# A change to a kernel

A Trainium2 kernel in raw Bass. Each change is traced through the code before it is run; then its result is given, and at the end why.

## The inputs

From the reference program:

~~~python
D_MODEL = 1024
BATCH = 1
SEQ = 512
DEPTH = 1
DEC_BATCH = 8
DEC_SEQ = 8
PAST_LEN = 2048
PAGE_SIZE = 128
N_HEADS = 8
HEAD_DIM = 128
HD_ATT = N_HEADS * HEAD_DIM
ATT_SCALE = HEAD_DIM ** -0.5
N_IDX_HEADS = 8
IDX_DIM = 64
IDX_SCALE = IDX_DIM ** -0.5 * N_IDX_HEADS ** -0.5
TOPK_MAX = 256
Q_BLOCK = 32
N_BUCKETS = 32
MAX_DISTANCE = 128
CHUNK = 128
SG_GROUPS = 8
SG_GROUP_DIM = 128
D_SG = SG_GROUPS * SG_GROUP_DIM
D_FF = 2816
CONV_W = 3
EPS = 1e-6
IN_SPLIT_SIZES = (HD_ATT, HD_ATT, HD_ATT, N_IDX_HEADS * IDX_DIM, N_IDX_HEADS, IDX_DIM, D_SG, D_SG, D_MODEL, D_MODEL)
W_IN_COLS = sum(IN_SPLIT_SIZES)
kernel_name = 'hybrid_dsa_gmlp_convffn_step'
_drawn_inputs = setup_inputs
def setup_inputs(seed: int = 0) -> dict:
    key = jax.random.key(seed)
    ks = jax.random.split(key, 24)
    f32 = jnp.float32
    n_pages = PAST_LEN // PAGE_SIZE
    n_used = DEC_BATCH * n_pages
    n_phys = n_used + n_used // 4
    def nrm(k, shape, scale=1.0):
        return jax.random.normal(k, shape, f32) * scale
    page_table = jax.random.permutation(ks[6], n_phys)[:n_used].reshape(DEC_BATCH, n_pages).astype(jnp.int32)
    return {
        'x_prompt': nrm(ks[0], (BATCH, SEQ, D_MODEL)),
        'x_sample': nrm(ks[1], (DEC_BATCH, DEC_SEQ, D_MODEL)),
        'cache_k': nrm(ks[2], (DEPTH, n_phys, PAGE_SIZE, N_HEADS, HEAD_DIM)),
        'cache_v': nrm(ks[3], (DEPTH, n_phys, PAGE_SIZE, N_HEADS, HEAD_DIM)),
        'cache_idx_k': nrm(ks[4], (DEPTH, n_phys, PAGE_SIZE, IDX_DIM)),
        'state_ffn_conv': nrm(ks[5], (DEPTH, DEC_BATCH, CONV_W - 1, 2 * D_FF)),
        'page_table': page_table,
        'rel_bias': nrm(ks[7], (N_BUCKETS, N_HEADS), 0.5),
        'norm_mix_g': 1.0 + nrm(ks[8], (DEPTH, D_MODEL), 0.05),
        'w_in': nrm(ks[9], (DEPTH, D_MODEL, W_IN_COLS), D_MODEL ** -0.5),
        'sg_norm_g': 1.0 + nrm(ks[10], (DEPTH, D_SG), 0.05),
        'sg_w_s': nrm(ks[11], (DEPTH, SG_GROUPS, CHUNK, CHUNK), CHUNK ** -0.5),
        'sg_b': 1.0 + nrm(ks[12], (DEPTH, SG_GROUPS, CHUNK), 0.05),
        'w_branch_a': nrm(ks[13], (DEPTH, HD_ATT, D_MODEL), HD_ATT ** -0.5),
        'w_branch_b': nrm(ks[14], (DEPTH, D_SG, D_MODEL), D_SG ** -0.5),
        'w_out': nrm(ks[15], (DEPTH, D_MODEL, D_MODEL), D_MODEL ** -0.5),
        'norm_ffn_g': 1.0 + nrm(ks[16], (DEPTH, D_MODEL), 0.05),
        'w_up': nrm(ks[17], (DEPTH, D_MODEL, 2 * D_FF), D_MODEL ** -0.5),
        'ffn_conv_w': nrm(ks[18], (DEPTH, CONV_W, 2 * D_FF), CONV_W ** -0.5),
        'ffn_conv_b': nrm(ks[19], (DEPTH, 2 * D_FF), 0.01),
        'w_down': nrm(ks[20], (DEPTH, D_FF, D_MODEL), D_FF ** -0.5),
        'norm_final_g': 1.0 + nrm(ks[21], (D_MODEL,), 0.05),
    }
def setup_inputs(seed=0):
    import zlib
    import numpy as np
    out = dict(_drawn_inputs(seed))
    spreads = {}
    factors = {'sg_b': 3.138, 'ffn_conv_b': 8.0}
    for name, (base, spread) in spreads.items():
        noise = np.random.default_rng([zlib.crc32(name.encode()), seed]).standard_normal(out[name].shape)
        drawn = base * np.exp(spread * noise) if base else spread * noise
        out[name] = jnp.asarray(drawn.astype(out[name].dtype))
    for name, factor in factors.items():
        out[name] = (out[name] * factor).astype(out[name].dtype)
    return out
~~~

## The kernel

This version passes the check below. Parts that the changes do not touch are left out, as marked.

~~~python
import math
from contextlib import ExitStack
import numpy as np
import concourse.bass as bass
from concourse import mybir
F32 = mybir.dt.float32
F32R = mybir.dt.float32r
I32 = mybir.dt.int32
ALU = mybir.AluOpType
ACT = mybir.ActivationFunctionType
AX_X = mybir.AxisListType.X
P = 128
D = 1024
KT = D // P
TP = 512
NB_, NS = 8, 8
TS = NB_ * NS
T = TP + TS
HALF = T // 2
R = 5
H, HD = 8, 128
IDX = 64
PAGE, NPAGES = 128, 16
PAST = PAGE * NPAGES
NKEY = PAST + NS
NPG = NPAGES + 1
NCOL = NPG * PAGE
HKEY = PAST // 2 + NS
FF = 2816
FB = FF // P
TOPK_P, TOPK_S = 128, 256
EPS = 1e-6
ATT_SCALE = HD ** -0.5
IDX_SCALE = IDX ** -0.5 * 8 ** -0.5
NEG = -float(2 ** 120)
MARK = -3.4028234663852886e38
ARENA = 16512
BIASW = 384
COL = dict(q=0, k=1024, v=2048, iq=3072, iw=3584, ik=3592, su=3656, sv=4680, ga=5704, gb=6728)
SP_OFF = [0, 128, 384, 768]
SP_COLS = 1280
_CONST = [('ident', 128), ('newcausal', 8), ('newblock', 64), ('caus', 128), ('bd', 64), ('rep', 64),
          ('swap', 128), ('dup', 128), ('selp', 512), ('selT', 256), ('hmask', 8), ('bucket', BIASW), ('lane', 8)]
KEPT = 6
# ... lines 45 to 48 left out
NCONST = _at
NKEPT = sum(w for _, w in _CONST[:KEPT])
def shape_constants():
    c = np.zeros((P, NCONST), np.float32)
    def put(name, a):
        o, w = COFF[name]
        a = np.asarray(a, np.float32).reshape(a.shape[0], -1)
        c[:a.shape[0], o:o + w] = a
# ... lines 57 to 74 left out
    put('newcausal', np.where(t[None, :] <= np.tile(t, 2 * NB_)[:, None], 0.0, NEG))
    b = np.repeat(np.arange(NB_), NS)
    put('newblock', np.tile(np.where(b[:, None] == b[None, :], 0.0, NEG), (2, 1)))
# ... lines 78 to 80 left out
    put('rep', (t[:, None] == np.tile(t, NB_)[None, :]).astype(np.float32))
# ... lines 82 to 87 left out
    put('lane', np.tile(2 * (i % 32)[:, None], (1, 8)))
    return c
def hybrid_kernel(nc, x_prompt, x_sample, cache_k, cache_v, cache_idx_k, state_ffn_conv, page_table, rel_bias,
# ... lines 91 to 95 left out
    bias_scr = nc.dram_tensor("bias_scratch", (P, H, BIASW), F32, kind="Internal").ap()
    mask_scr = nc.dram_tensor("mask_scratch", (TS, NCOL), F32, kind="Internal").ap()
    sv_scr = nc.dram_tensor("sv_scratch", (R, P, D), F32, kind="Internal").ap()
    side_scr = {k: nc.dram_tensor(f"{k}_scratch", (P, KT, T), F32, kind="Internal").ap() for k in ('ga', 'gb', 'su')}
    x_scr = [nc.dram_tensor(f"x_scratch{i}", (P, KT, T), F32, kind="Internal").ap() for i in range(2)]
    class Singles:
        def __init__(self, banks):
            self.banks, self.fills, self.slots = banks, 0, {}
        def add(self, *name):
            self.slots[name] = (self.fills, self.fills % self.banks, self.fills // self.banks)
            self.fills += 1
    class Pairs:
        def __init__(self):
            self.uses, self.at, self.slots = [0, 0], 0, {}
        def add(self, *name, at=None):
            at = self.at if at is None else at
            self.slots[name] = (at, self.uses[at])
            self.uses[at] += 1
            self.at = 1 - at
    single, pair = Singles(4), Pairs()
    def rows(*cs):
        return [('sv', c, r) for c in cs for r in range(R)]
    side = ([('ga', c) for c in range(8)] + [('gb', c) for c in range(4)] + rows(0, 1)
            + [('gb', c) for c in range(4, 8)] + [('su', c) for c in range(6)] + rows(2, 3)
            + [('su', c) for c in range(6, 8)])
    side_at, todo = {}, list(side)
    def steps(tile):
        return KT if tile[0] == 'sv' else 2 * KT
# ... lines 124 to 128 left out
    def quota(place):
        if place[0] == 'V':
            return 2 if place[3] % (4 if place[1] == 0 else 2) == 1 else 1
        if place[0] == 'K':
            return 4 + place[3]
        return {'start': 32, 'softmax': 16, 'end': 16}[place[0]]
# ... lines 135 to 173 left out
    single.add('s1n')
    pair.add('ssn', at=0)
    for c in range(8):
        pair.add('k', c)
    for r in range(R):
        for q in range(2):
            single.add('kt', r, q)
    for c in range(4):
        for r in range(R):
            pair.add('v', c, r)
    for r in range(4):
        single.add('pl', 0, r)
    for h in range(H + 1):
        if h < H:
            if h + 1 < H:
                for r in range(4):
                    single.add('pl', h + 1, r)
        if h:
            single.add('pv', h - 1)
        if h < H:
            for r in range(4):
                single.add('pt', h, r)
    for place in places:
        for tile, first, _ in part_at[place]:
            if first == 0:
                pair.add(*tile)
    for G in range(2):
        single.add('kl', G, NPAGES)
# ... lines 202 to 210 left out
    for c in range(8):
        pair.add('wa', c)
    single.add('w', 0)
    single.add('w', 1)
# ... lines 215 to 237 left out
    NW, NH = 3, 2
    chunks, slot_value, chunk_list = {}, [0] * NW, []
    def add_chunk(name, loads, last_tile):
        n = len(chunk_list)
        slot_value[n % NW] += 16 * loads
        chunks[name] = (n, slot_value[n % NW])
        chunk_list.append((name, last_tile))
# ... lines 245 to 263 left out
    DOWN = [(0, 0), (1, 0), (0, 1), (1, 1)] + [(c, kh) for c in range(2, 8) for kh in range(2)]
# ... lines 265 to 267 left out
    with ctx:
        def at(name, off, words, dt=F32, rows=P):
            return nc.alloc_sbuf_tensor_at(name, [rows, words], dt, offset=ARENA + 4 * off)
        def blocks(a, n):
            return a.rearrange("p (n c) -> p n c", n=n)
        BLK = KT * T
# ... lines 274 to 288 left out
        ST = at("ST", o_st, 120)
        VT = at("VT", o_vt, 200)
        ones = at("ones", o_ones, P)
        PTAB = at("PTAB", o_ptab, NB_ * NPAGES, I32, 1)
        CST = at("CST", o_cst, NCONST)
        NBr = blocks(at("NBr", o_nbr, 272)[:, :], 2)
        W = [at(f"W{i}", o_w + 2048 * i, 2048) for i in range(NW)]
        WL = [at(f"WL{i}", o_w + 2048 * i, 2048, F32R) for i in range(NW)]
        WH = [at(f"WH{i}", o_wh + 2048 * i, 2048, F32R) for i in range(NH)]
        R1 = at("R1", o_r1, 9728)
        R2 = at("R2", o_r2, 4608)
        SR = at("SR", o_sr, NCOL)
        R3 = at("R3", o_r3, 7424)
        RB = at("RB", o_rb, 2048)
        IKWT = blocks(at("IKWT", o_ikw, 360)[:, :], 5)
        IWS = blocks(at("IWS", o_ikw + 360, 40)[:, :], 5)
        KROW = at("KROW", o_ikw + 400, 32, I32)
        PROW = at("PROW", o_rb, 32, I32)
        class Act:
            def __init__(self, name, hi, lo, n=KT):
                self.whole = blocks(at(name, lo, n * T)[:, :], n)
                self.hi = blocks(at(name + "_hi", hi, n * T, F32R)[:, :], n)
                self.lo = blocks(at(name + "_lo", lo, n * T, F32R)[:, :], n)
            def hi_block(self, k):
                return self.hi[:, k, :]
            def lo_block(self, k):
                return self.lo[:, k, :]
            def whole_block(self, k):
                return self.whole[:, k, :]
# ... lines 318 to 322 left out
        GAT = blocks(at("GAT", o_xl, BLK)[:, :], KT)
        GBT = blocks(at("GBT", o_xh, BLK)[:, :], KT)
# ... lines 325 to 327 left out
        SQ = [blocks(at(f"SQ{i}", o, BLK)[:, :], KT) for i, o in enumerate((o_xh, o_r1, o_x))]
        YN = SQ[2]
        xT = [xT0, xT1, xT2]
        oaT, obT, mT = oa.whole, ob.whole, mg.whole
        NG = 18
        GA = [[at(f"G{i}{s}", o, 2 * T * n, d) for i, (o, n) in enumerate(((o_r1, NG), (o_xh, FB - NG)))]
              for s, d in (("", F32), ("_hilo", F32R))]
        o_conv = o_r1 + 2 * T * NG
        CV = at("CV", o_conv, 4752)
        RSF = at("RSF", o_conv + 4752, T)
        STH = at("STH", o_tmp, 1496)
        STG = at("STG", o_tmp, 2 * T)
        KNEW = blocks(STG[:, 128:640], H)
        stage = [STG[:, T * i:T * i + T] for i in range(2)]
        def gated(f, part):
            g, i = (0, f) if f < NG else (1, f - NG)
            return GA[1][g][:, 2 * T * i + T * part:2 * T * i + T * part + T]
        def gated_whole(f):
            g, i = (0, f) if f < NG else (1, f - NG)
            return GA[0][g][:, 2 * T * i + T:2 * T * i + 2 * T]
        def const(name, rows=P):
            o, w = COFF[name]
            return CST[0:rows, o:o + w]
        ident = const('ident')
        XL = blocks(R1[:, 0:5120], 5)
        BV = blocks(R1[:, 5120:8192], H)
        RBB = blocks(R1[0:32, 8192:9216], H)
        VR = blocks(R1[:, 9216:9472], 2)
        RBT = R1[0:32, 9472:9480]
        iqT = blocks(R2[:, 0:2304], 4)
        IKW = R2[:, 2304:2880]
        IKPAD = blocks(R2[:, 2880:3904], 2)
        MS = R3[:, 0:SP_COLS]
        IQB = blocks(R3[:, 1280:1792], 4)
        IQSW = blocks(R3[:, 1792:2048], 4)
        IKN = [R3[:, 2048 + 512 * i:2560 + 512 * i].rearrange("p (j a d) -> p j a d", j=4, a=2) for i in range(4)]
        IKT = [R3[:, 4096 + 512 * i:4608 + 512 * i] for i in range(2)]
        RL = [R3[:, 5120 + 512 * i:5632 + 512 * i] for i in range(2)]
        RL2 = [R3[:, 6144 + 512 * i:6656 + 512 * i] for i in range(2)]
        SWM = blocks(R3[:, 7168:7424], 4)
        IKNEW = blocks(ST[:, 0:32], 4)
        RLN = ST[:, 32:64]
        TMP32 = blocks(ST[:, 64:96], 4)
        IWC = ST[:, 96:100]
        MAX8P = ST[:, 100:108]
        M8 = ST[TS:P, 16:24]
        EDGE, ABOVE, EQUAL, ALLOWED, SECOND = (ST[:, i:i + 1] for i in range(5))
        RS = [SR[:, 0:T], RSF[:, :], RSF[:, :]]
        S, S1 = SR[:, 0:HKEY], SR[:, NCOL - HKEY:NCOL]
        MASK = SR[:, 0:NCOL - 1024]
        BEST, OTHER = STG[:, 640:896], STG[:, 896:1152]
        BT = blocks(RB[:, 0:2048], H)
        qT = blocks(R2[:, :], H)
        V = blocks(R1[:, 0:4096], 4)
        kT = blocks(R1[:, 4096:8704], H)
        Vn = R1[:, 8704:9728]
        MB = R3[:, 1280:2560]
        L = [R3[:, 2560 + 1280 * i:3840 + 1280 * i] for i in range(2)]
        PT = blocks(R3[:, 5120:7168], 4)
        KO = [R3[:, 5120 + 1024 * i:6144 + 1024 * i] for i in range(2)]
        ring = [R1[:, 1024 * i:1024 * i + 1024] for i in range(8)]
        LS = blocks(R2[:, 0:2 * NCOL], 2)
        OS = [blocks(R2[:, 256 * i:256 * i + 256], 2) for i in range(2)]
        MG = SR
        QN = blocks(R1[:, 8192:8704], H)
        NBd = [R2[:, 4352:4608], at("NBd1", o_ikw, 256)[:, :]]
        PTs = R3[:, 0:2 * NCOL].rearrange("p (g k c) -> p g k c", g=2, k=NPG)
        QB = R3[:, 4352:6400].rearrange("p (g h j c) -> p g h j c", g=2, h=H, j=4)
        kTn = blocks(R3[:, 6400:7424], H)
        KH = [R1[:, 2048 * i:2048 * i + 2048] for i in range(4)]
        KTB = [blocks(a, 2) for a in (RB[:, 0:2048], R3[:, 0:2048], R3[:, 2048:4096])]
        SV = blocks(R1[:, 4608:9728], 5)
        SG = R3[:, 0:1024]
        SB = blocks(R3[:, 1024:2048], 8)
        WS = blocks(R3[:, 2048:3072], 8)
        WT = blocks(R3[:, 3072:4096], 8)
        BD = blocks(R3[0:TS, 4096:4608], 8)
        TMPS = [SR[:, 576 * i:576 * i + 576] for i in range(2)]
        JUNK = SR[:, 1152:2176]
        HPb = [[CV[:, 594 * (2 * i + k):594 * (2 * i + k) + 594] for k in range(2)] for i in range(2)]
        CB = [[CV[:, 2376 + 592 * (2 * i + k):2968 + 592 * (2 * i + k)] for k in range(2)] for i in range(2)]
        SRAW = blocks(R1[:, 5760:6528], 6)
        STT_ = STH[:, 0:704]
        HCP = STH[:, 704:792]
        HCS = STH[:, 792:1496]
        CO = blocks(RB[:, 0:896], 7)
        YO = blocks(R1[:, 0:1024 * R], R)
        MX = [ST[:, 24 + 16 * i:28 + 16 * i] for i in range(2)]
        NM = [ST[:, 28 + 16 * i:32 + 16 * i] for i in range(2)]
        SU = [ST[:, 32 + 16 * i:36 + 16 * i] for i in range(2)]
        RC = [ST[:, 36 + 16 * i:40 + 16 * i] for i in range(2)]
        SS = ST[:, 60:65]
        PEAKS = blocks(ST[:, 112:118], 2)
        PS = ctx.enter_context(nc.psum_tensor("PS", [P, 8, 512], F32))
        sems = {}
        def S_(name):
            if name not in sems:
                sems[name] = ctx.enter_context(nc.semaphore(name))
            return sems[name]
# ... lines 427 to 435 left out
        def bank(*n):
            return PS[:, 4 + single.slots[n][1], :]
        def pbank(*n):
            return PS[:, 2 * pair.slots[n][0]:2 * pair.slots[n][0] + 2, :]
        def ptile(*n):
            return pbank(*n)[:, :, 0:HALF]
        def halves(a):
            return a.rearrange("p (a t) -> p a t", a=2)
        def filled(e, *n):
            if n in single.slots:
                e.wait_ge(single_filled, single.slots[n][0] + 1)
            else:
                at, use = pair.slots[n]
                e.wait_ge(pair_filled[at], use + 1)
        def drained(e, *n):
            if n in single.slots:
                e.wait_ge(single_drained[single.slots[n][1]], single.slots[n][2] + 1)
            else:
                at, use = pair.slots[n]
                e.wait_ge(pair_drained[at], use + 1)
        def claim(e, *n):
            if n in single.slots:
                _, k, use = single.slots[n]
                if use:
                    e.wait_ge(single_drained[k], use)
            else:
                k, use = pair.slots[n]
                if use:
                    e.wait_ge(pair_drained[k], use)
        def drains(*n):
            return single_drained[single.slots[n][1]] if n in single.slots else pair_drained[pair.slots[n][0]]
        def width(r):
            return P if r < 4 else TS
        def chunk_used(e, n):
            name, last_tile = chunk_list[n]
            if name[0] == 'dn' and name[2] == 0:
                e.wait_ge(S_("down_halves"), name[1] + 1)
            else:
                filled(e, *last_tile)
        def key_freed(e, G, n):
            if n >= 4:
                e.wait_ge(S_("k_transposed"), 32 * G + n - 3)
            elif G:
                e.wait_ge(S_("v_pages_used"), 64 * G - 6 + 2 * n)
            elif n == 2:
                filled(e, 'pv', H - 1)
                e.wait_ge(S_("v_stored"), 32)
        def page_freed(e, G, n):
            if n < 8:
                e.wait_ge(S_("k_transposed"), 32 * G + 29 + n // 2)
            else:
                e.wait_ge(S_("v_pages_used"), 64 * G + n - 7)
        def next_chunk(tile):
            n = chunk_of(tile)
            return chunk_list[n + NW][0] if chunk_list[n][1] == tile else None
        def chunk_of(tile):
            return chunks[(tile[0], tile[1])][0] if tile[0] == 'sv' else chunks[(tile[0], tile[1] // 2)][0]
        def chunk_words(name):
            return {'ikw': 72 * KT, 'dn': 11 * P}.get(name[0], 256 * KT)
        POOL_SPLITS = ('k', 'v')
# ... lines 496 to 500 left out
        def split_low(e, *name):
            n, c = chunks[name][0], chunk_words(name)
            e.wait_ge(S_("high_ready"), n + 1)
            e.tensor_tensor(WL[n % NW][:, 0:c], W[n % NW][:, 0:c], WH[n % NH][:, 0:c].bitcast(F32),
                            ALU.subtract).then_inc(low_count[name][0], 1)
        def down_splits(c):
            return (4 + c,) if c < 2 else (2 * c + 2, 2 * c + 3) if c < 7 else ()
# ... lines 508 to 522 left out
            def after(*tile):
                for n in first.get(tile, ()):
                    if n + 1 < len(chunk_list):
                        split(*chunk_list[n + 1][0])
            return after
        def page_id(e, b, kp):
            return e.value_load(PTAB[0:1, b * NPAGES + kp:b * NPAGES + kp + 1], min_val=0, max_val=n_phys - 1)
        def idx_pages(e, s, a):
            kc, p = s // 4, s % 4
            for j in range(4):
                v = page_id(e, 2 * p + a, 4 * kc + j)
                e.dma_start(IKN[s % 4][:, j, a, :], cache_idx_k[0, bass.ds(v, 1), :, :].rearrange("o p d -> (o p) d"))\
                    .then_inc(idx_in[a][s % 4], 16)
        def load_page(e, G, n):
            page_freed(e, G, n)
            v = page_id(e, 4 * G + n // 16, n % 16)
            e.dma_start(ring[(n + 4) % 8], cache_v[0, bass.ds(v, 1)].rearrange("o p h d -> (o p) (h d)"))\
                .then_inc(page_in[n % 8], 16)
        def load_keys(e, G, n):
            key_freed(e, G, n)
            kp, a = n // 2, n % 2
            e.indirect_dma_start(out=KH[(n + 2) % 4], out_offset=None,
                                 in_=cache_k[0].rearrange("n (k r) h d -> (n k) (r h d)", r=2),
                                 in_offset=bass.IndirectOffsetOnAxis(ap=KROW[:, 16 * G + kp:16 * G + kp + 1], axis=0),
                                 element_offset=2 * D * a).then_inc(key_in[n % 4], 16)
# ... lines 548 to 611 left out
            def side_loads(*place):
                for tile in side_at.get(place, ()):
                    name = next_chunk(tile)
                    if name:
                        load_chunk(name)
# ... lines 617 to 692 left out
        def _(pool):
            steps = [0]
            def link(ins):
                steps[0] += 1
                ins.then_inc(S_("pool_step"), 1)
                pool.wait_ge(S_("pool_step"), steps[0])
# ... lines 699 to 754 left out
            def bias_mask(h):
                for r in range(4):
                    if h:
                        drained(pool, 'pl', h - 1, r)
                    o = SP_OFF[r] + P * (r - 1)
                    if r > 1:
                        pool.tensor_scalar(MB[:, SP_OFF[r]:o], MS[:, SP_OFF[r]:o], BT[:, h, 0:1], None, ALU.add)
                    if r == 0:
                        last = pool.tensor_tensor(MB[:, 0:128], MS[:, 0:128], BT[:, h, 128:256], ALU.add)
                    else:
                        last = pool.tensor_tensor(MB[:, o:o + 256], MS[:, o:o + 256], BT[:, h, :], ALU.add)
                    last.then_inc(S_("bias_mask_ready"), 1)
# ... lines 767 to 777 left out
            pool.wait_ge(S_("k_stored1"), 32)
            filled(pool, 'pl', H - 1, 3)
            link(pool.tensor_copy(KNEW, kT[:, :, TP:T]))
            link(pool.tensor_copy(QN, qT[:, :, TP:T]))
            load_keys(pool, 0, 0)
            load_keys(pool, 0, 1)
            filled(pool, 'pv', H - 1)
            drained(pool, 'pv', H - 1)
            pool.memset(QB, 0.0).then_inc(S_("queries_cleared"), 1)
            load_keys(pool, 0, 2)
            load_keys(pool, 0, 3)
# ... lines 789 to 820 left out
            def squares_sum(i):
                for k in range(1, 7):
                    pool.wait_ge(S_("squares_act"), (0, 4, 12)[i] + k + 1)
                    pool.tensor_tensor(SQ[i][:, 0, :], SQ[i][:, 0, :], SQ[i][:, k, :], ALU.add)\
                        .then_inc(S_("squares_summed"), 1)
                    pool.wait_ge(S_("squares_summed"), 6 * i - 6 + k)
# ... lines 827 to 854 left out
        def _(pe):
            def done(ins, *n):
                ins.then_inc(single_filled if n in single.slots else pair_filled[pair.slots[n][0]], 1)
            def split(name, width, nk=KT):
                n = chunks[name][0]
                pe.wait_ge(*low_count[name])
                return (blocks(WH[n % NH][:, 0:nk * width], nk), blocks(WL[n % NW][:, 0:nk * width], nk))
            def products(out, wts, cols, x, k, n, tokens, first, last):
                hi, lo = wts
                pe.matmul(out, hi[:, k, cols], x.hi_block(n)[:, tokens], start=first, stop=False)
                pe.matmul(out, hi[:, k, cols], x.lo_block(n)[:, tokens], start=False, stop=False)
                return pe.matmul(out, lo[:, k, cols], x.hi_block(n)[:, tokens], start=False, stop=last)
            def project3(name, wts, cols, x, ready=None):
                claim(pe, *name)
                m = cols.stop - cols.start
                for a in range(2):
                    for k in range(KT):
                        if ready and a == 0:
                            ready(k)
                        last = products(ptile(*name)[0:m, a, :], wts, cols, x, k, k,
                                        slice(HALF * a, HALF * a + HALF), k == 0, k == KT - 1)
                done(last, *name)
            def column(c):
                return slice(P * (c % 2), P * (c % 2) + P)
            def rms_sum(i, k):
# ... lines 880 to 885 left out
                for a in range(2):
# ... lines 887 to 890 left out
                    if k == KT - 1:
                        done(last, 'rms', i, a)
            def row_tile(kind, c, r, first=0, last=KT):
                hi, lo = split((kind, c), 256)
                if first == 0:
                    claim(pe, kind, c, r)
                out, t = pbank(kind, c, r)[0:width(r), 0, 0:256], slice(P * r, P * r + width(r))
                for k in range(first, last):
                    pe.matmul(out, xn1.hi_block(k)[:, t], hi[:, k, :], start=(k == 0), stop=False)
                    pe.matmul(out, xn1.hi_block(k)[:, t], lo[:, k, :], start=False, stop=False)
                    end = pe.matmul(out, xn1.lo_block(k)[:, t], hi[:, k, :], start=False, stop=(k == KT - 1))
                if last == KT:
                    done(end, kind, c, r)
            def column_tile(kind, c, first=0, last=2 * KT):
                wts = split((kind, c // 2), 256)
                if first == 0:
                    claim(pe, kind, c)
                for n in range(first, last):
                    a, k = n // KT, n % KT
                    end = products(ptile(kind, c)[:, a, :], wts, column(c), xn1, k, k,
                                   slice(HALF * a, HALF * a + HALF), k == 0, k == KT - 1)
                if last == 2 * KT:
                    done(end, kind, c)
            def side_parts(*place):
                for tile, first, last in part_at[place]:
                    (row_tile if tile[0] == 'sv' else column_tile)(*tile, first, last)
            pe.wait_ge(S_("ident_in"), 16)
            for r in range(R):
                pe.wait_ge(S_(f"x_in{r}"), 16)
# ... lines 920 to 1021 left out
            def prompt_logits(h):
                for r in range(4):
                    claim(pe, 'pl', h, r)
                    done(pe.matmul(bank('pl', h, r)[:, 0:P * (r + 1)], qT[:, h, P * r:P * r + P],
                                   kT[:, h, 0:P * (r + 1)], start=True, stop=True), 'pl', h, r)
            for c in range(4):
                if c == 3:
                    prompt_logits(0)
                for r in range(R):
                    row_tile('v', c, r)
            drained(pe, 'v', 3, 4)
            for h in range(H + 1):
                if h < H:
                    if h + 1 < H:
                        prompt_logits(h + 1)
                if h:
                    drained(pe, 'pt', h - 1, 3)
                    claim(pe, 'pv', h - 1)
                    for s in range(4):
                        last = pe.matmul(bank('pv', h - 1)[:, P * s:TP], V[:, s, HD * (h - 1):HD * h],
                                         PT[:, s, P * s:TP], start=(s == 0), stop=(s == 3), skip_group_check=True)
                    done(last, 'pv', h - 1)
                if h < H:
                    for r in range(4):
                        pe.wait_ge(S_("probs_ready"), 4 * h + r + 1)
                        claim(pe, 'pt', h, r)
                        for s in range(r + 1):
                            last = pe.transpose(bank('pt', h, r)[:, P * s:P * s + P],
                                                L[h % 2][:, SP_OFF[r] + P * s:SP_OFF[r] + P * s + P], ident)
                        done(last, 'pt', h, r)
            side_parts('start')
            for G in range(2):
                if G == 0:
# ... lines 1055 to 1204 left out
        def _(act):
            def split_high(*name):
                n, value = chunks[name]
                act.wait_ge(weights_in[n % NW], value)
                if n >= NH:
                    chunk_used(act, n - NH)
                c = chunk_words(name)
                act.activation(WH[n % NH][:, 0:c], W[n % NW][:, 0:c], ACT.Copy).then_inc(S_("high_ready"), 1)
            def square(i, kind, c):
                if kind:
                    drained(act, kind, c)
                act.activation(SQ[i][:, c, :], xT[i][:, c, :], ACT.Square).then_inc(S_("squares_act"), 1)
            def root(i):
                drained(act, 'rms', i, 0)
                drained(act, 'rms', i, 1)
                act.activation(RS[i], RS[i], ACT.Sqrt).then_inc(S_("rms_root"), 1)
            def high(x, k, ready, value, signal):
                act.wait_ge(S_(ready), value)
                act.activation(x.hi_block(k), x.whole_block(k), ACT.Copy).then_inc(S_(signal), 1)
            after = split_after(split_high)
            def side_tile(*tile):
# ... lines 1226 to 1241 left out
            def sides(*place):
                for tile in side_at.get(place, ()):
                    side_tile(*tile)
            def query(c):
                after('q', c)
                filled(act, 'q', c)
                act.activation(halves(qT[:, c, :]), ptile('q', c), ACT.Copy, scale=ATT_SCALE).then_inc(drains('q', c), 1)
            for r in range(R):
                filled(act, 'x', r, 0)
                act.activation(xT0[:, 0:4, P * r:P * r + width(r)], blocks(bank('x', r, 0), 4)[:, :, 0:width(r)],
                               ACT.Copy).then_inc(drains('x', r, 0), 1)
            drained(act, 'x', R - 1, 0)
            for k in range(4):
# ... lines 1255 to 1257 left out
            for h in range(H):
                filled(act, 'bias', h)
                act.activation(BV[:, h, :], bank('bias', h)[:, 0:BIASW], ACT.Copy).then_inc(drains('bias', h), 1)
            for k in range(KT):
                high(xn1, k, "xn_whole", k + 1, "xn_high")
            for m in range(4):
                after('iq', m)
                filled(act, 'iq', m)
                act.activation(halves(iqT[:, m, :]), ptile('iq', m), ACT.Copy).then_inc(drains('iq', m), 1)
            after('ikw')
            filled(act, 'ikw')
            act.activation(halves(IKW[0:72, :]), ptile('ikw')[0:72], ACT.Copy).then_inc(drains('ikw'), 1)
            k = 0
            for r in range(1, 4):
# ... lines 1272 to 1278 left out
            for s in range(18):
                if s < 16:
                    filled(act, 't', s)
                    if s >= 2:
                        filled(act, 's1', s - 2)
                    act.activation(IKT[s % 2], bank('t', s), ACT.Copy).then_inc(drains('t', s), 1)
                if 1 <= s < 17:
                    filled(act, 's1', s - 1)
# ... lines 1287 to 1292 left out
                    act.activation(RL2[(s - 1) % 2], bank('s1', s - 1), ACT.Relu).then_inc(drains('s1', s - 1), 1)
                if s % 2 == 1 and s < 16:
                    query(s // 2)
            filled(act, 's1n')
            act.activation(RLN, bank('s1n')[:, 0:32], ACT.Relu).then_inc(drains('s1n'), 1)
            act.wait_ge(S_("bias_out"), 16)
            for c in range(8):
                after('k', c)
                filled(act, 'k', c)
                act.activation(halves(kT[:, c, :]), ptile('k', c), ACT.Copy).then_inc(drains('k', c), 1)
            for r in range(R):
                for q in range(2):
                    filled(act, 'kt', r, q)
                    if r >= 2 and q == 0:
                        act.wait_ge(S_(f"k_stored{r % 2}"), 16 * (r // 2))
                    act.activation(KO[r % 2][0:width(r), 512 * q:512 * q + 512], bank('kt', r, q)[0:width(r)],
                                   ACT.Copy).then_inc(drains('kt', r, q), 1)
            def prompt_exp(h):
                act.wait_ge(S_("max_ready"), h + 1)
                for r in range(4):
                    n, o = P * (r + 1), SP_OFF[r]
                    last = act.activation(L[h % 2][:, o:o + n], L[h % 2][:, o:o + n], ACT.Exp,
                                          bias=NM[h % 2][:, r:r + 1], accum_out=SU[h % 2][:, r:r + 1])
                last.then_inc(S_("exp_done"), 1)
            for c in range(4):
# ... lines 1318 to 1322 left out
                if c == 3:
                    after('v', 3, 0)
                    prompt_exp(0)
                for r in range(R):
                    if c < 3:
                        after('v', c, r)
                    filled(act, 'v', c, r)
                    dst = V[:, r, 256 * c:256 * c + 256] if r < 4 else Vn[0:TS, 256 * c:256 * c + 256]
                    act.activation(dst, pbank('v', c, r)[0:width(r), 0, 0:256], ACT.Copy).then_inc(drains('v', c, r), 1)
            for h in range(H + 1):
                if h:
                    filled(act, 'pv', h - 1)
                    if h == 1:
                        act.wait_ge(S_("x_out"), 16)
                    act.activation(oaT[:, h - 1, 0:TP], bank('pv', h - 1), ACT.Copy).then_inc(drains('pv', h - 1), 1)
                if h < H:
                    if h == 0:
                        act.wait_ge(S_("k_stored0"), 48)
                        act.wait_ge(S_("k_stored1"), 32)
                    for r in range(4):
                        filled(act, 'pt', h, r)
                        act.activation(PT[:, 0:r + 1, P * r:P * r + P], blocks(bank('pt', h, r), 4)[:, 0:r + 1, :],
                                       ACT.Copy).then_inc(drains('pt', h, r), 1)
                    if h + 1 < H:
                        prompt_exp(h + 1)
            act.wait_ge(S_("queries_cleared"), 1)
            for G in range(2):
                for bb in range(4):
                    for j in range(4):
                        t = TP + 32 * G + 8 * bb
                        last = act.activation(QB[32 * bb:32 * bb + 32, G, :, j, 8 * bb:8 * bb + 8],
                                              qT[32 * j:32 * j + 32, :, t:t + 8], ACT.Copy)
            last.then_inc(S_("sample_queries"), 1)
            act.wait_ge(S_("sample_mask"), 1)
            act.dma_start(mask_scr[:, 0:1024], MASK[0:TS, 0:1024]).then_inc(S_("mask_out"), 16)
            act.dma_start(mask_scr[:, 1024:NCOL], MASK[TS:P, :]).then_inc(S_("mask_out"), 16)
# ... lines 1359 to 1387 left out
            for g in range(8):
                act.activation(oa.hi_block(g), oa.whole_block(g), ACT.Copy).then_inc(S_("oa_high"), 1)
            sides('end')
            after('wa', 0)
# ... lines 1392 to 1412 left out
            def gated_high(f):
                act.wait_ge(S_("act_whole"), f + 1)
                act.activation(gated(f, 0), gated_whole(f), ACT.Copy).then_inc(S_("act_high"), 1)
            for f in range(FB):
                for k in range(2):
# ... lines 1418 to 1451 left out
        def _(dve):
            steps = [0]
            def link(ins):
                steps[0] += 1
                ins.then_inc(S_("dve_step"), 1)
                dve.wait_ge(S_("dve_step"), steps[0])
            def low(x, k, ready, value, signal):
                dve.wait_ge(S_(ready), value)
                dve.tensor_tensor(x.lo_block(k), x.whole_block(k), x.hi_block(k).bitcast(F32), ALU.subtract)\
                    .then_inc(S_(signal), 1)
            after = split_after(lambda *name: split_low(dve, *name) if name[0] not in POOL_SPLITS else None)
            def squares_low():
                for k in range(4, 8):
                    dve.tensor_tensor(SQ[0][:, k, :], xT0[:, k, :], xT0[:, k, :], ALU.mult)\
                        .then_inc(S_("squares_dve"), 1)
# ... lines 1467 to 1473 left out
                def whole(k):
                    dst = YN if i == 2 else (xn1, xn2)[i].whole
                    dve.scalar_tensor_tensor(dst[:, k, :], xT[i][:, k, :], VT[:, gcol + k:gcol + k + 1], RS[i],
                                             ALU.mult, ALU.mult).then_inc(S_("xn_whole"), 1)
# ... lines 1478 to 1525 left out
            def prompt_best(r):
                n, o = P * (r + 1), SP_OFF[r]
                for k in range(TOPK_P // 8):
                    link(dve.max(MAX8P, MS[:, o:o + n]))
                    link(dve.match_replace(MS[:, o:o + n], MAX8P, MS[:, o:o + n], MARK))
                dve.tensor_scalar(MS[:, o:o + n], MS[:, o:o + n], MARK, NEG, ALU.not_equal, ALU.mult)\
                    .then_inc(S_("prompt_mask"), 1)
# ... lines 1533 to 1565 left out
            for i in range(TOPK_S // 8):
# ... lines 1567 to 1570 left out
                else:
                    dve.max(eight, rest).then_inc(S_("best_lists"), 1)
            def sample_mask():
                both = STG[:, 640:1152]
                dve.wait_ge(S_("other_lists"), 32)
                link(dve.tensor_tensor(S1[:, 0:TOPK_S], BEST, backwards(OTHER), ALU.max))
                link(dve.tensor_reduce(EDGE, S1[:, 0:TOPK_S], AX_X, ALU.min))
                link(dve.tensor_scalar(S1[:, 0:2 * TOPK_S], both, EDGE, 0.0, ALU.is_gt, ALU.add, accum_out=ABOVE))
                link(dve.tensor_scalar(S1[:, 0:TOPK_S], OTHER, EDGE, 0.0, ALU.is_equal, ALU.add, accum_out=EQUAL))
                link(dve.scalar_tensor_tensor(ALLOWED, EQUAL, SECOND, ABOVE, ALU.mult, ALU.add))
                link(dve.tensor_scalar(ALLOWED, ALLOWED, -1.0, float(TOPK_S), ALU.mult, ALU.add))
                link(dve.tensor_scalar(S1, S, EDGE, None, ALU.is_equal))
                link(dve.tensor_tensor_scan(S1, S1, S, 0.0, ALU.add, ALU.bypass))
                link(dve.tensor_scalar(S1, S1, ALLOWED, None, ALU.is_le))
                link(dve.scalar_tensor_tensor(S1, S, EDGE, S1, ALU.is_equal, ALU.mult))
                link(dve.scalar_tensor_tensor(S1, S, EDGE, S1, ALU.is_gt, ALU.add))
                link(dve.tensor_scalar(M8, S1[TS:P, 1024:HKEY], 0.0, NEG, ALU.is_equal, ALU.mult))
                link(dve.tensor_scalar(MASK[:, 0:1024], S1[:, 0:1024], 0.0, NEG, ALU.is_equal, ALU.mult))
                dve.memset(MASK[TS:P, 1024 + TS:], NEG)
                dve.tensor_tensor(MASK[TS:P, 1024:1024 + TS].rearrange("p (b t) -> p b t", b=8),
                                  const('newblock')[TS:P, :].rearrange("p (b t) -> p b t", b=8),
                                  M8[:, None, :].broadcast_to([TS, 8, 8]), ALU.add).then_inc(S_("sample_mask"), 1)
            def prompt_max(h):
                for r in range(4):
                    n, o = P * (r + 1), SP_OFF[r]
                    dve.wait_ge(S_("bias_mask_ready"), 4 * h + r + 1)
                    filled(dve, 'pl', h, r)
                    dve.tensor_tensor_reduce(out=L[h % 2][:, o:o + n], in0=bank('pl', h, r)[:, 0:n], in1=MB[:, o:o + n],
                                             scale=1.0, scalar=MARK, op0=ALU.add, op1=ALU.max,
                                             accum_out=MX[h % 2][:, r:r + 1]).then_inc(drains('pl', h, r), 1)
                drained(dve, 'pl', h, 3)
                dve.tensor_scalar(NM[h % 2], MX[h % 2], -1.0, None, ALU.mult).then_inc(S_("max_ready"), 1)
            prompt_max(0)
            sample_mask()
            for h in range(H):
                dve.wait_ge(S_("exp_done"), h + 1)
                link(dve.reciprocal(RC[h % 2], SU[h % 2]))
# ... lines 1608 to 1615 left out
            def splits(*place):
                for tile in side_at.get(place, ()):
                    after(*tile)
            splits('start')
            for G in range(2):
                def logits(kp):
                    filled(dve, 'kl', G, kp)
                    for g in range(2):
                        out, mask = LS[:, g, P * kp:P * kp + P], MG[:, P * kp:P * kp + P]
                        here = bank('kl', G, kp)[:, P * g:P * g + P]
                        if kp >= NPAGES - 1:
                            mask = out
                        if kp < NPAGES:
                            out, here, mask = by_rest(out), blocks(here, 4), by_rest(mask)
                        last = dve.scalar_tensor_tensor(out, here, NBr[:, g, 0:1], mask, ALU.add, ALU.add)
                    last.then_inc(drains('kl', G, kp), 1)
                def transposed(kp):
                    for a in range(2):
                        n = 2 * kp + a
                        dve.wait_ge(key_in[n % 4], 16 * (8 * G + n // 4 + 1))
                        if n in (1, 2):
                            if G == 0:
                                filled(dve, 'pv', H - 1)
                            else:
                                filled(dve, 'o', 0, 3)
                        if n >= 3:
                            if n % 2 == 0:
                                filled(dve, 'kl', G, (n - 3) // 2)
                            else:
                                dve.wait_ge(S_("k_half_used"), 16 * G + (n - 3) // 2 + 1)
                        elif G and n == 0:
                            filled(dve, 'kl', 0, NPAGES - 1)
                        dve.transpose(KTB[n % 3], blocks(KH[(n + 2) % 4], 2))\
# ... lines 1649 to 1670 left out
                link(dve.tensor_reduce(MX[0][:, 0:2], PEAKS, AX_X, ALU.max))
                dve.tensor_scalar(NM[0][:, 0:2], MX[0][:, 0:2], -1.0, None, ALU.mult).then_inc(S_("sample_max"), 1)
                splits('softmax', G)
                dve.wait_ge(S_("sample_exp"), 2 * G + 2)
# ... lines 1675 to 1752 left out
            def residual(kind, x, back, c):
                filled(dve, kind, c)
                dve.wait_ge(S_(back), 16)
                dve.tensor_tensor(halves(x[:, c, :]), halves(x[:, c, :]), ptile(kind, c), ALU.add)\
                    .then_inc(drains(kind, c), 1)
# ... lines 1758 to 1767 left out
            def gated_low(f):
                dve.wait_ge(S_("act_high"), f + 1)
                dve.tensor_tensor(gated(f, 1), gated_whole(f), gated(f, 0).bitcast(F32), ALU.subtract)\
                    .then_inc(S_("act_ready"), 1)
            for f in range(FB):
# ... lines 1773 to 1785 left out
                dve.tensor_tensor(a[:, 0:TP], cg[:, 0:TP], cv[:, 0:TP], ALU.mult)
                dve.tensor_tensor(blocks(a[:, TP:T], 8), window(cg), window(cv), ALU.mult).then_inc(S_("act_whole"), 1)
                if f:
                    gated_low(f - 1)
# ... lines 1790 to 1811 left out
def backwards(a):
    n = a.shape[-1]
    return bass.AP(a.tensor, a.offset + n - 1, [a.ap[0], [-1, n]])
def by_rest(a):
    return a.rearrange("p (k r) -> p r k", r=4)
def window(c):
    return bass.AP(c.tensor, c.offset + 514, [c.ap[0], [10, 8], [1, 8]])
_INS = ['x_prompt', 'x_sample', 'cache_k', 'cache_v', 'cache_idx_k', 'state_ffn_conv', 'page_table', 'rel_bias',
        'norm_mix_g', 'w_in', 'sg_norm_g', 'sg_w_s', 'sg_b', 'w_branch_a', 'w_branch_b', 'w_out', 'norm_ffn_g',
        'w_up', 'ffn_conv_w', 'ffn_conv_b', 'w_down', 'norm_final_g']
_OUTS = [(1, TP, D), (NB_, NS, D), (1, 1, TP, H, HD), (1, 1, TP, H, HD), (1, 1, TP, IDX), (1, 1, 2, 2 * FF),
         (1, NB_, NS, H, HD), (1, NB_, NS, H, HD), (1, NB_, NS, IDX), (1, NB_, 2, 2 * FF), (1, NB_, NS, D)]
def kernel(**inputs):
# ... lines 1825 to 1828 left out
    for name in _INS:
        a = np.ascontiguousarray(inputs[name])
        arrays[f"in_{name}"] = a
        args.append(nc.dram_tensor(f"in_{name}", a.shape, mybir.dt.from_np(a.dtype), kind="ExternalInput").ap())
    c = shape_constants()
    arrays["in_consts"] = c
    args.append(nc.dram_tensor("in_consts", c.shape, F32, kind="ExternalInput").ap())
    for i, shape in enumerate(_OUTS):
        args.append(nc.dram_tensor(f"out_{i}", shape, F32, kind="ExternalOutput").ap())
# ... lines 1838 to 1841 left out
~~~

## The check

Each version is built for the chip and then run in the instruction-level simulator with its race detector on. The run must end, and the outputs must be finite and agree with the reference within bounds. A version can fail by a data race, a semaphore race, a deadlock, NaN or inf, wrong values, a read of memory that it has not written, or a refusal by the build. The simulator fills memory that was never written with NaN and refuses most reads of bytes that still belong to an earlier tile.

## Change 1, to the kernel above

~~~diff
--- before.py
+++ after.py
@@ -188,11 +188,6 @@
             if h + 1 < H:
                 for r in range(4):
                     single.add('pl', h + 1, r)
-        if h:
-            single.add('pv', h - 1)
-        if h < H:
-            for r in range(4):
-                single.add('pt', h, r)
     for place in places:
         for tile, first, _ in part_at[place]:
             if first == 0:
@@ -439,6 +434,8 @@
             return PS[:, 2 * pair.slots[n][0]:2 * pair.slots[n][0] + 2, :]
         def ptile(*n):
             return pbank(*n)[:, :, 0:HALF]
+        TURNED = [PS[:, 0, 0:128], PS[:, 0, 128:384], PS[:, 1, 0:384], PS[:, 2, :]]
+        HEAD_OUT = PS[:, 3, :]
         def halves(a):
             return a.rearrange("p (a t) -> p a t", a=2)
         def filled(e, *n):
@@ -478,7 +475,7 @@
             elif G:
                 e.wait_ge(S_("v_pages_used"), 64 * G - 6 + 2 * n)
             elif n == 2:
-                filled(e, 'pv', H - 1)
+                e.wait_ge(S_("head_made"), H)
                 e.wait_ge(S_("v_stored"), 32)
         def page_freed(e, G, n):
             if n < 8:
@@ -781,8 +778,8 @@
             link(pool.tensor_copy(QN, qT[:, :, TP:T]))
             load_keys(pool, 0, 0)
             load_keys(pool, 0, 1)
-            filled(pool, 'pv', H - 1)
-            drained(pool, 'pv', H - 1)
+            pool.wait_ge(S_("head_made"), H)
+            pool.wait_ge(S_("head_out"), H)
             pool.memset(QB, 0.0).then_inc(S_("queries_cleared"), 1)
             load_keys(pool, 0, 2)
             load_keys(pool, 0, 3)
@@ -901,6 +898,7 @@
                     end = pe.matmul(out, xn1.lo_block(k)[:, t], hi[:, k, :], start=False, stop=(k == KT - 1))
                 if last == KT:
                     done(end, kind, c, r)
+            side_first = {pair.slots[tile][0]: tile for tile in side[1::-1]}
             def column_tile(kind, c, first=0, last=2 * KT):
                 wts = split((kind, c // 2), 256)
                 if first == 0:
@@ -913,6 +911,8 @@
                     done(end, kind, c)
             def side_parts(*place):
                 for tile, first, last in part_at[place]:
+                    if tile == side_first[1] and first == 0:
+                        pe.wait_ge(S_("head_out"), H)
                     (row_tile if tile[0] == 'sv' else column_tile)(*tile, first, last)
             pe.wait_ge(S_("ident_in"), 16)
             for r in range(R):
@@ -1030,25 +1030,26 @@
                 for r in range(R):
                     row_tile('v', c, r)
             drained(pe, 'v', 3, 4)
+            drained(pe, 'v', 3, 3)
             for h in range(H + 1):
                 if h < H:
                     if h + 1 < H:
                         prompt_logits(h + 1)
                 if h:
-                    drained(pe, 'pt', h - 1, 3)
-                    claim(pe, 'pv', h - 1)
+                    pe.wait_ge(S_("turned_out"), 4 * h)
+                    if h > 1:
+                        pe.wait_ge(S_("head_out"), h - 1)
                     for s in range(4):
-                        last = pe.matmul(bank('pv', h - 1)[:, P * s:TP], V[:, s, HD * (h - 1):HD * h],
+                        last = pe.matmul(HEAD_OUT[:, P * s:TP], V[:, s, HD * (h - 1):HD * h],
                                          PT[:, s, P * s:TP], start=(s == 0), stop=(s == 3), skip_group_check=True)
-                    done(last, 'pv', h - 1)
+                    last.then_inc(S_("head_made"), 1)
                 if h < H:
                     for r in range(4):
                         pe.wait_ge(S_("probs_ready"), 4 * h + r + 1)
-                        claim(pe, 'pt', h, r)
                         for s in range(r + 1):
-                            last = pe.transpose(bank('pt', h, r)[:, P * s:P * s + P],
+                            last = pe.transpose(TURNED[r][:, P * s:P * s + P],
                                                 L[h % 2][:, SP_OFF[r] + P * s:SP_OFF[r] + P * s + P], ident)
-                        done(last, 'pt', h, r)
+                        last.then_inc(S_("turned"), 1)
             side_parts('start')
             for G in range(2):
                 if G == 0:
@@ -1308,9 +1309,9 @@
                     act.activation(KO[r % 2][0:width(r), 512 * q:512 * q + 512], bank('kt', r, q)[0:width(r)],
                                    ACT.Copy).then_inc(drains('kt', r, q), 1)
             def prompt_exp(h):
-                act.wait_ge(S_("max_ready"), h + 1)
                 for r in range(4):
                     n, o = P * (r + 1), SP_OFF[r]
+                    act.wait_ge(S_("max_ready"), 4 * h + r + 1)
                     last = act.activation(L[h % 2][:, o:o + n], L[h % 2][:, o:o + n], ACT.Exp,
                                           bias=NM[h % 2][:, r:r + 1], accum_out=SU[h % 2][:, r:r + 1])
                 last.then_inc(S_("exp_done"), 1)
@@ -1330,21 +1331,21 @@
                     dst = V[:, r, 256 * c:256 * c + 256] if r < 4 else Vn[0:TS, 256 * c:256 * c + 256]
                     act.activation(dst, pbank('v', c, r)[0:width(r), 0, 0:256], ACT.Copy).then_inc(drains('v', c, r), 1)
             for h in range(H + 1):
+                if h + 1 < H:
+                    prompt_exp(h + 1)
                 if h:
-                    filled(act, 'pv', h - 1)
+                    act.wait_ge(S_("head_made"), h)
                     if h == 1:
                         act.wait_ge(S_("x_out"), 16)
-                    act.activation(oaT[:, h - 1, 0:TP], bank('pv', h - 1), ACT.Copy).then_inc(drains('pv', h - 1), 1)
+                    act.activation(oaT[:, h - 1, 0:TP], HEAD_OUT, ACT.Copy).then_inc(S_("head_out"), 1)
                 if h < H:
                     if h == 0:
                         act.wait_ge(S_("k_stored0"), 48)
                         act.wait_ge(S_("k_stored1"), 32)
                     for r in range(4):
-                        filled(act, 'pt', h, r)
-                        act.activation(PT[:, 0:r + 1, P * r:P * r + P], blocks(bank('pt', h, r), 4)[:, 0:r + 1, :],
-                                       ACT.Copy).then_inc(drains('pt', h, r), 1)
-                    if h + 1 < H:
-                        prompt_exp(h + 1)
+                        act.wait_ge(S_("turned"), 4 * h + r + 1)
+                        act.activation(PT[:, 0:r + 1, P * r:P * r + P], blocks(TURNED[r], r + 1),
+                                       ACT.Copy).then_inc(S_("turned_out"), 1)
             act.wait_ge(S_("queries_cleared"), 1)
             for G in range(2):
                 for bb in range(4):
@@ -1590,6 +1591,10 @@
                 dve.tensor_tensor(MASK[TS:P, 1024:1024 + TS].rearrange("p (b t) -> p b t", b=8),
                                   const('newblock')[TS:P, :].rearrange("p (b t) -> p b t", b=8),
                                   M8[:, None, :].broadcast_to([TS, 8, 8]), ALU.add).then_inc(S_("sample_mask"), 1)
+            def negated(h, r):
+                drained(dve, 'pl', h, r)
+                dve.tensor_scalar(NM[h % 2][:, r:r + 1], MX[h % 2][:, r:r + 1], -1.0, None, ALU.mult)\
+                    .then_inc(S_("max_ready"), 1)
             def prompt_max(h):
                 for r in range(4):
                     n, o = P * (r + 1), SP_OFF[r]
@@ -1598,10 +1603,11 @@
                     dve.tensor_tensor_reduce(out=L[h % 2][:, o:o + n], in0=bank('pl', h, r)[:, 0:n], in1=MB[:, o:o + n],
                                              scale=1.0, scalar=MARK, op0=ALU.add, op1=ALU.max,
                                              accum_out=MX[h % 2][:, r:r + 1]).then_inc(drains('pl', h, r), 1)
-                drained(dve, 'pl', h, 3)
-                dve.tensor_scalar(NM[h % 2], MX[h % 2], -1.0, None, ALU.mult).then_inc(S_("max_ready"), 1)
+                    if r:
+                        negated(h, r - 1)
+                negated(h, 3)
+            sample_mask()
             prompt_max(0)
-            sample_mask()
             for h in range(H):
                 dve.wait_ge(S_("exp_done"), h + 1)
                 link(dve.reciprocal(RC[h % 2], SU[h % 2]))
@@ -1635,7 +1641,7 @@
                         dve.wait_ge(key_in[n % 4], 16 * (8 * G + n // 4 + 1))
                         if n in (1, 2):
                             if G == 0:
-                                filled(dve, 'pv', H - 1)
+                                dve.wait_ge(S_("head_made"), H)
                             else:
                                 filled(dve, 'o', 0, 3)
                         if n >= 3:
~~~

### Trace

1. The hunks in order.
- Singles lose `('pv', h)` and `('pt', h, r)`.
- `TURNED` is added in PS banks 0, 0, 1, 2, and `HEAD_OUT` in bank 3.
- `key_freed` and Pool wait on `head_made` and `head_out`.
- `side_first` plus a `head_out` wait guards the first side tile on pair 1.
- PE adds `drained('v', 3, 3)`. It uses `turned_out`, `head_out`, `head_made` and `turned` in place of claims and fills.
- `prompt_exp` waits on `max_ready` per r, and moves to the top of ACT's head loop.
- ACT's copies read `HEAD_OUT` and `TURNED`.
- `negated` writes NM column by column, and `sample_mask()` precedes `prompt_max(0)`.
- `transposed` waits `head_made` >= 8.

2. Single numbering. Do the removed slots leave the counters consistent? `single.add` now goes straight from pl(h) to pl(h+1). With four fills per head and four banks, pl(h+1, r) reuses the bank of pl(h, r). `claim` waits for the drain of that bank, and DVE's `tensor_tensor_reduce` gives that drain. PE issues pl(0), then pl(1) at h=0, up to pl(7) at h=6, in the order of the adds. The removed increments leave together with their waits. Every printed reader of 'pt' and 'pv' is replaced, so this holds.

3. Entry to banks 0 to 3. Pair p covers banks 2p and 2p+1. The last two v tiles, (3,3) and (3,4), sit on alternate pairs, and both are now waited as drained before the head loop. The first transposes, which write banks 0 to 2, and the first head product, in bank 3, therefore come after the old readers.

4. Exit from those banks. At h=8 PE waits `turned_out` >= 32, so banks 0 to 2 are read before `side_parts('start')`. Bank 3 is still being read by ACT's copy of head 7. `side[1::-1]` is ga 1 then ga 0, which are on different pairs, so `side_first[1]` exists. Its first part waits `head_out` >= 8, and the pair 0 tile never touches bank 3. The exit is ordered.

5. Reuse from head to head. At h=1 PE waits `turned_out` >= 4 before the product, and only then transposes head 1. At h=4 it waits 16 and `head_out` >= 3, so head 2's output has been copied before head 3's product. At h=8 it waits `head_out` >= 7. Each bank is free of the previous head's reader. PT is also covered: ACT waits `head_made` >= h before it writes PT for head h.

6. Reuse inside one head. TURNED[0] is `PS[:, 0, 0:128]` and TURNED[1] is `PS[:, 0, 128:384]`: bytes 0 to 511 and 512 to 1535 of the same 2 KiB bank, on all four quadrants. At h=0, r=0, PE waits `probs_ready` >= 1, transposes into bank 0 and raises `turned` to 1. ACT waits `turned` >= 1 and reads bank 0. PE's next wait is `probs_ready` >= 2, followed by two transposes into bank 0. Does anything hold those for ACT's copy? `turned_out` is waited by PE only at the next h, with 4h. The removed `claim(pe, 'pt', h, r)` had given r=0 and r=1 separate banks, and nothing replaces that separation here.

7. Could `probs_ready` carry the order indirectly? Its producer lies in left-out lines. In the printed ACT code, ACT's `turned_out` for (0,0) follows `prompt_exp(1)`, and the (0,1) copy needs `turned` >= 2. If the producer of probs (0,1) waited on `turned_out` >= 1, the diff would have to show that new semaphore there, and it does not. The probabilities of r=1 depend on `exp_done` and the reciprocal, both earlier than the r=0 transpose. The last trip, h=7, has the same shape: `turned` 29 lets ACT read bank 0 while `probs_ready` >= 30 lets PE write it. The Trainium skill's PSUM page says that a TensorE write and a ScalarE read in one bank and quadrant at once are a collision even at disjoint columns, and that the guard must be by bank. This pair is unordered in all eight heads.

8. TURNED[2] is in bank 1 and TURNED[3] in bank 2, each alone. HEAD_OUT is alone in bank 3. No second pair of this kind arises.

9. `negated`. After the reduction of r=1, DVE waits for the drain of r=0, then negates MX column 0 and raises `max_ready` to 4h+1. At r=3 it negates column 2, and `negated(h, 3)` gives 4h+4. ACT waits 4h+r+1, so it sees the right column. The MX read follows a completion wait. L column ranges 0, 128, 384, 768 are disjoint, so exp of r beside the reduction of r+1 touches different bytes. MX, NM, SU and RC occupy ST 24 to 55.

10. Moved `prompt_exp(h+1)`. ACT at h=0 waits `max_ready` 5 to 8. That needs pl(1), which PE issues before any wait on ACT's head copies, and bias masks that need pl(0) drained. DVE needs `exp_done` 1, given during the c=3 v pass. For a middle h=3, exp(4) needs pl(4), which PE issues before its product of head 2. The call of `prompt_max(h+1)` is left out, but no printed wait closes a cycle. L[(h+1)%2] was read by the transposes of h-1, which precede pl(h+1) on PE; the tensor page states that matmuls complete in program order.

11. `sample_mask()` first. It waits `other_lists` >= 32, whose issuer is left out. Its ST columns 0 to 4 and 16 to 23, and SR and STG 640 to 1151, do not meet L, MB or MX. KNEW, at STG 128 to 639, is separate. Moving it delays `max_ready`, and nothing printed makes the lists depend on that.

12. Decode entry. Pool clears QB (R3 4352 to 6399), which covers parts of L[1] and PT, after `head_made` and `head_out` reach 8. DVE's KTB[1] and KTB[2] over MS, MB and L wait `head_made` >= 8, which follows all transposes. Both are ordered.

13. Weighing. The entry, the exit, the per-head reuse and the statistics close. What stays open is bank 0, where the r=1 transposes and ACT's copy of r=0 have no wait between them. Their bytes are disjoint, so values would survive in a byte-wise view; a check of PSUM by bank reports it at head 0. Forecast: a PSUM bank conflict, with the remaining doubt on whether the detector looks at whole banks.

Verdict before the run: it fails with a data race (chance of passing: 40 in 100).

### Result

The version failed with a data race.

~~~text
PsumBankConflict: PSUM bank conflict (core 0): Activation READ(PS) and the earlier PE WRITE(PS) both use PSUM bank 0, partitions 0-31, and nothing orders them: the earlier instruction is PE instruction #1748 and engine Activation is only synchronized with PE instructions through #1746.
Prior Instruction I-6920 :  PE Matmult out=[dt.float32@PS_set+256:[[4096, 128], [1, 128]]] in=[dt.float32@CST_53_set:[[1880, 128], [1, 128]], dt.float32@R3_66_set+2816:[[7424, 128], [1, 128]]] start_tensor_calc=True stop_tensor_calc=True is_transpose=True tile_size=(128, 128) tile_position=(0, 0)  update:S[turned]++1
Current Instruction I-17618 : ACT Activation wait:S[turned]>=1 out=[dt.float32@R3_66_set+5120:[[7424, 128], [1, 128]]] in=[dt.float32@PS_set:[[4096, 128], [1, 128]], 0, 1, 0] func=ActivationFunctionType.Copy  update:S[turned_out]++1
~~~

## Trying a fix

Step 6 found it. PE #1748, at `PS_set+256`, is the second r=1 transpose into `TURNED[1]`; ACT I-17618 reads `TURNED[0]` after only `turned` >= 1. Both are bank 0. ACT must wait for both rows' transposes; PE already waits 4h `turned_out` before the next head.

~~~diff
--- before.py
+++ after.py
@@ -1344,5 +1344,5 @@
                         act.wait_ge(S_("k_stored1"), 32)
                     for r in range(4):
-                        act.wait_ge(S_("turned"), 4 * h + r + 1)
+                        act.wait_ge(S_("turned"), 4 * h + max(r + 1, 2))
                         act.activation(PT[:, 0:r + 1, P * r:P * r + P], blocks(TURNED[r], r + 1),
                                        ACT.Copy).then_inc(S_("turned_out"), 1)
~~~

For r=0 the wait becomes 4h+2, so ACT first reads bank 0 after all three transposes into it; the next head's writes wait for `turned_out` 4h+4. PE needs no ACT copy between r=0 and r=1, so no cycle appears among the printed waits. Rows 2 and 3 keep their counts. The remaining doubt is a second fault behind the first, such as the early `sample_mask()` or the moved `prompt_exp`, whose partners are partly left out. Chance of passing: 84 in 100.

The patched version passed the check.

With the wait of 4h+2 the check reports no conflict in bank 0 and no second fault; the version was not run on a chip. The patch cures the fault. It gives up starting ACT's r=0 copy before r=1's transposes. "ACT must wait for both rows' transposes" is too strong: a PE wait on `turned_out` >= 4h+1 before r=1's transposes would also order the pair. The run tested `sample_mask()` first and the moved `prompt_exp` only together.

## Why change 1 failed

The rule that decides the case is in the Trainium skill's PSUM page: accesses by two engines are guarded by bank and quadrant, not by address. Before the change, `single.add('pt', h, r)` gave successive rows different banks, and `claim(pe, 'pt', h, r)` waited for a bank's last reader.

A chip could be harmed too, whenever the two accesses overlap in time: the same page measures a TensorE write beside a ScalarE read as a collision error, with colliding reads mostly wrong.

The trace in hindsight. The forecast was right. Step 6 decided it, and its counts and byte ranges stand when recounted. It credits `claim(pe, 'pt', h, r)` with the separate banks of r=0 and r=1, but `single.add` gave them; the claim only waited for the earlier use of a bank. Step 7 inferred the left-out producer of `probs_ready` from the absence of a change there, and the message confirms for the reported pair that no order came through it. Steps 10 and 11 also rested partly on left-out calls and list producers; the patched version keeps those parts, so the check found no fault in them. The doubt in step 13 about whole banks is settled: the detector compares banks.

To carry over. When a change packs outputs that had separate PSUM banks into one bank, take each access by one engine with each access by another engine in the same bank and quadrant, and check that a wait orders the two, in either direction. Disjoint columns do not separate the engines.
